# A change to a kernel

A Trainium2 kernel in raw Bass. Each change is traced through the code before it is run; then its result is given, and at the end why.

## The inputs

From the reference program:

~~~python
D_MODEL = 1024
BATCH = 1
SEQ = 512
DEPTH = 2
GRID_W = 64
CTX_LEN = 256
N_MIXERS = 4
GROUP_WIDTH = D_MODEL // N_MIXERS
D_MIX = N_MIXERS * GROUP_WIDTH
HEAD_DIM = 64
BLOCK = 128
ROPE_THETA = 10000.0
EPS = 1e-6
NEG_INF = -1e30
N_MOD = 6
A_HEADS = GROUP_WIDTH // HEAD_DIM
A_KV_HEADS = 2
WINDOW = 128
POOL_SIZES = (2, 4, 8, 16)
POOL_GROUP = GROUP_WIDTH // len(POOL_SIZES)
C_NOPE = 64
C_ROPE = 32
C_V = 64
C_HEADS = GROUP_WIDTH // C_V
C_Q_RANK = D_MODEL // 4
C_KV_RANK = D_MODEL // 8
D_HEADS = GROUP_WIDTH // HEAD_DIM
D_KV_HEADS = 2
D_FF = -(-(8 * D_MODEL) // (3 * 256)) * 256
IN_WIDTHS = (A_HEADS * HEAD_DIM, A_KV_HEADS * HEAD_DIM, A_KV_HEADS * HEAD_DIM,
             GROUP_WIDTH,
             C_Q_RANK, C_KV_RANK, C_ROPE,
             D_HEADS * HEAD_DIM, D_KV_HEADS * HEAD_DIM, D_KV_HEADS * HEAD_DIM)
IN_SPLITS = tuple(int(v) for v in np.cumsum(IN_WIDTHS)[:-1])
IN_WIDTH = int(sum(IN_WIDTHS))
_drawn_inputs = setup_inputs
def setup_inputs(seed: int = 0) -> dict:
    key = jax.random.key(seed)
    ks = jax.random.split(key, 23)
    f32 = jnp.float32
    L, D = DEPTH, D_MODEL
    def nrm(k, shape, scale):
        return jax.random.normal(k, shape, f32) * scale
    def gain(k, shape):
        return 1.0 + 0.02 * jax.random.normal(k, shape, f32)
    return {
        'x': nrm(ks[0], (BATCH, SEQ, D), 1.0),
        'c': nrm(ks[1], (BATCH, D), 1.0),
        'ctx': nrm(ks[2], (BATCH, CTX_LEN, D), 1.0),
        'c_ctx': nrm(ks[3], (D,), 1.0),
        'w_ada': nrm(ks[4], (L, D, N_MOD * D), 0.5 * D ** -0.5),
        'b_ada': nrm(ks[5], (L, N_MOD * D), 0.02),
        'g_pre1': gain(ks[6], (L, D)),
        'g_post1': gain(ks[7], (L, D)),
        'w_in': nrm(ks[8], (L, D, IN_WIDTH), D ** -0.5),
        'a_sink': nrm(ks[9], (L, A_HEADS), 1.0),
        'pool_w': nrm(ks[10], (L, len(POOL_SIZES), POOL_GROUP, POOL_GROUP), POOL_GROUP ** -0.5),
        'pool_scale': gain(ks[11], (L, GROUP_WIDTH)),
        'c_gq': gain(ks[12], (L, C_Q_RANK)),
        'c_wuq': nrm(ks[13], (L, C_Q_RANK, C_HEADS * (C_NOPE + C_ROPE)), C_Q_RANK ** -0.5),
        'c_gkv': gain(ks[14], (L, C_KV_RANK)),
        'c_wukv': nrm(ks[15], (L, C_KV_RANK, C_HEADS * (C_NOPE + C_V)), C_KV_RANK ** -0.5),
        'd_gq': gain(ks[16], (L, HEAD_DIM)),
        'd_gk': gain(ks[17], (L, HEAD_DIM)),
        'w_out': nrm(ks[18], (L, D_MIX, D), D_MIX ** -0.5),
        'g_pre2': gain(ks[19], (L, D)),
        'g_post2': gain(ks[20], (L, D)),
        'w_gu': nrm(ks[21], (L, D, 2 * D_FF), D ** -0.5),
        'w_down': nrm(ks[22], (L, D_FF, D), D_FF ** -0.5),
    }
def setup_inputs(seed=0):
    import zlib
    import numpy as np
    out = dict(_drawn_inputs(seed))
    spreads = {}
    factors = {'g_pre1': 7.058,
     'g_post1': 6.791,
     'a_sink': 8.0,
     'pool_scale': 7.3,
     'c_gq': 8.0,
     'c_gkv': 8.0,
     'd_gq': 8.0,
     'd_gk': 8.0,
     'g_pre2': 5.314,
     'g_post2': 7.2}
    for name, (base, spread) in spreads.items():
        noise = np.random.default_rng([zlib.crc32(name.encode()), seed]).standard_normal(out[name].shape)
        drawn = base * np.exp(spread * noise) if base else spread * noise
        out[name] = jnp.asarray(drawn.astype(out[name].dtype))
    for name, factor in factors.items():
        out[name] = (out[name] * factor).astype(out[name].dtype)
    return out
~~~

## The kernel

This version passes the check below. Parts that the changes do not touch are left out, as marked.

~~~python
from contextlib import ExitStack
import concourse.bass as bass
from concourse import mybir
F32 = mybir.dt.float32
F32R = mybir.dt.float32r
BF16 = mybir.dt.bfloat16
ALU = mybir.AluOpType
ACT = mybir.ActivationFunctionType
AX = mybir.AxisListType
LAYERS = 2
P = 128
D = 1024
DC = D // P
CTX, LAT = 256, 512
TOK = CTX + LAT
NB = TOK // P
CB = CTX // P
FF = 2816
FG = (8, 8, 6)
N_IN, N_OUT = 14, DC
TILES = N_IN + N_OUT + sum(2 * j + DC for j in FG)
(VA, VD, CQ0, CQ1, CKV, KR, QD0, QD1, KD, QA0, QA1, KA, UB0, UB1) = range(N_IN)
EPS = 1e-6
PAD = 8
PW = PAD + CTX + 2 * PAD + LAT + PAD
# ... lines 26 to 50 left out
AUX = ([("sum", "pre1"), ("bc", "pre1"), ("sum", "cq"), ("bc", "cq"), ("sum", "ckv"), ("bc", "ckv"),
        ("sum", "qd0")] + [("lq", h) for h in range(4)] + [("bc", "qd0"), ("sum", "qd1")]
       + [("lk", h) for h in range(4)] + [("lv", 0), ("lv", 1), ("sum", "kd"), ("bc", "qd1"), ("bc", "kd")])
AUX2 = [("sum", "post1"), ("bc", "post1"), ("sum", "pre2"), ("bc", "pre2")]
AUX3 = [("sum", "post2"), ("bc", "post2")]
NORMS = ["pre1", "cq", "ckv", "qd0", "qd1", "kd", "post1", "pre2", "post2"]
def query_blocks(l):
    return list(range(CB if l == LAYERS - 1 else 0, NB))
def query_range(l, h, kb):
    t0 = CTX if l == LAYERS - 1 else 0
    if kb < CB:
        return t0, TOK
    if HEADS[h][0] != "A":
        return CTX, TOK
    j = kb - CB
    return CTX + P * max(j - 1, 0), CTX + P * min(j + 2, LAT // P)
def key_spans(h, b):
    if b < CB:
        return [(0, 0, CTX, [])]
# ... lines 70 to 72 left out
    spans = [(0, 0, CTX, [])]
    for j in range(first, end, 2):
        n = min(2, end - j)
        masks = [(CTX + (jj - first) * P, "before" if jj < b else "after") for jj in range(j, j + n) if jj != b]
        spans.append((CTX + (j - first) * P, j * P, n * P, masks))
# ... lines 78 to 81 left out
def product_order(l):
# ... lines 83 to 88 left out
    order += [(("tile", l, i), i % 2) for i in range(N_IN)]
# ... lines 90 to 100 left out
    order += [(("tile", l, N_IN + m), m % 2) for m in range(N_OUT)] + alternate(AUX2)
    order += [(("tile", l, N_IN + N_OUT + f), f % 4) for f in range(TILES - N_IN - N_OUT)]
# ... lines 103 to 113 left out
def build(nc, x_t, cond, cond_t, ada_first, ada_t, stream, params, wuq_t, wukv_t, pool_w, consts, consts_b, rope_t, out_t):
    ctx = ExitStack()
    with ctx:
# ... lines 117 to 148 left out
        QK = sb("QK", [P, 20, TOK])
# ... lines 150 to 198 left out
        hi_made, split_done = sem("hi_made"), sem("split_done")
# ... lines 200 to 208 left out
        scaled, hi_ready, lo_ready = sem("scaled"), sem("hi_ready"), sem("lo_ready")
# ... lines 210 to 213 left out
        v_ones, last_ones = sem("v_ones"), sem("last_ones")
# ... lines 215 to 219 left out
        head_done = sem("head_done")
        x_new = sem("x_new")
        prod_step = sem("prod_step")
        silu_free = sem("silu_free")
        ada_copied = sem("ada_copied")
        act_hi_made = sem("act_hi_made")
        out_done = sem("out_done")
        def filled(eng, key):
            if key[0] == "tile":
                eng.wait_ge(tile_done, key[1] * TILES + key[2] + 1)
            else:
                eng.wait_ge(aux_done, AUXN[key])
        def read(eng, key):
            slot, use = PLAN[key]
            eng.wait_ge(read_out[slot], use + 1)
        def pt(key):
            return ps[PLAN[key][0]]
        def reads(key):
            return read_out[PLAN[key][0]]
        def nid(l, name):
            return l * len(NORMS) + NORMS.index(name)
        def streams(t0):
            return [(slice(CTX, TOK), 0)] + ([(slice(0, CTX), 1)] if t0 == 0 else [])
        def t0_of(l, name):
            return CTX if l == LAYERS - 1 and name in ("qd0", "qd1", "cq", "post1", "pre2", "post2") else 0
        def heads_in(name):
            return 2 if name in ("qd0", "qd1", "kd") else 1
        def scratch(c):
            return work[:, c, 0:TOK]
        RAW = {"cq": [QK[:, 0, :], QK[:, 1, :]], "ckv": [QK[:, 2, :]],
               "qd0": [QK[:, 9, :]], "qd1": [QK[:, 11, :]], "kd": [QK[:, 19, :]]}
        SQ = {"cq": [0, 1], "ckv": [2], "qd0": [0], "qd1": [1], "kd": [2]}
        MEAN = {"pre1": 0, "post1": 0, "pre2": 0, "post2": 0, "cq": 1, "ckv": 2, "qd0": 3, "qd1": 3, "kd": 3}
        B_ROW = {name: 0 if name == "kd" else 3 for name in NORMS}
        SWAP_ROW = (4, 1)
        def sq_count(l, name, n):
            return (4 * l + ("pre1", "post1", "pre2", "post2").index(name)) * DC + n
        def rope_count(l, n):
            return 2 * (6 * l + n)
        def norm_scaled(l, name, n):
            per = [("pre1", DC), ("cq", 2), ("ckv", 1), ("qd0", 1), ("qd1", 1), ("kd", 1), ("pre2", DC)]
            total = l * sum(k for _, k in per)
            for who, k in per:
                if who == name:
                    return total + n
                total += k
        COEFS = 4 * LAYERS
        EARLY = {2: 0, N_IN + 2: 1, N_IN + N_OUT + 2: 1}
        block = ctx.enter_context(nc.Block())
        @block.sync
        def _(sp):
            sp.dma_start(kf[:, :], consts).then_inc(consts_in, 16)
            sp.dma_start(kb16[:, :, :], consts_b).then_inc(consts_in, 16)
            sp.dma_start(par[:, :, :], params).then_inc(consts_in, 16)
            sp.dma_start(silu_t[:, :, :], cond_t).then_inc(cond_t_in, 16)
            def first_scale_weights(i):
                sp.dma_start(ada_w[:, i:i + 2, :, :], ada_first[:, i:i + 2]).then_inc(ada_first_in[i], 16)
# ... lines 277 to 288 stand in the diff
                sp.dma_start(poolw[:, :, :], pool_w[l]).then_inc(lora_in, 16)
                sp.dma_start(rope_tab[:, :, :], rope_t).then_inc(lora_in, 16)
            for l in range(LAYERS):
                base = l * TILES
                if l == 0:
                    for n in range(2):
                        sp.dma_start(w_raw[:, n, :, :], stream[n]).then_inc(raw_in[n], 16)
                    lowrank_weights(0)
                with sp.Fori(0, TILES // 2 - 1) as i:
                    for n in range(2):
                        sp.wait_ge(split_done, i * 2 + (base + n + 1))
                        sp.dma_start(w_raw[:, n, :, :], stream[i * 2 + (base + n + 2)]).then_inc(raw_in[n], 16)
                if l + 1 < LAYERS:
                    for n in range(2):
                        sp.wait_ge(split_done, base + TILES - 1 + n)
                        sp.dma_start(w_raw[:, n, :, :], stream[base + TILES + n]).then_inc(raw_in[n], 16)
                    sp.wait_ge(tile_done, base + TILES)
                    sp.wait_ge(x_new, (2 * l + 2) * DC)
                    sp.wait_ge(ada_used, 2 * (LAYERS * ADA - DC))
                    lowrank_weights(l + 1)
            for c in range(0, DC, 2):
                sp.wait_ge(x_new, (2 * LAYERS - 1) * DC + c + 2)
                sp.dma_start(out_t[:, c:c + 2, :], xT[:, c:c + 2, CTX:TOK]).then_inc(out_done, 16)
            sp.wait_ge(out_done, 16 * (DC // 2))
        @block.gpsimd
        def _(pool):
            def split_early(l, i):
                n, slot, e = l * TILES + i, i % 2, EARLY[i]
                pool.wait_ge(raw_in[slot], 16 * (n // 2 + 1))
                nc.gpsimd.tensor_scalar(early_hi[e][:, :, :], w_raw[:, slot, :, :], 0.0, 1.0,
                                        ALU.add, ALU.mult).then_inc(hi_made, 1)
                nc.gpsimd.nop().then_inc(slot_free, 1)
                pool.wait_ge(hi_made, n + 1)
                nc.gpsimd.tensor_tensor(early_lo[e][:, :, :], w_raw[:, slot, :, :],
                                        early_hi[e][:, :, :].bitcast(F32), ALU.subtract).then_inc(split_done, 1)
            def split_one(l, i):
                n = l * TILES + i
                split(n, i % 2, 16 * (n // 2 + 1), n - 1)
            def split(n, slot, round_, used_tiles):
                pool.wait_ge(raw_in[slot], round_)
                if used_tiles is not None:
                    pool.wait_ge(tile_done, used_tiles)
                    pool.wait_ge(slot_free, n - 1)
                    nc.gpsimd.tensor_tensor(tick[:, 1:2], tick[:, 0:1], tick[:, 0:1],
                                            ALU.add).then_inc(slot_free, 1)
                nc.gpsimd.tensor_scalar(w_hi[:, slot, :, :], w_raw[:, slot, :, :], 0.0, 1.0,
                                        ALU.add, ALU.mult).then_inc(hi_made, 1)
                pool.wait_ge(hi_made, n + 1)
                nc.gpsimd.tensor_tensor(w_lo[:, slot, :, :], w_raw[:, slot, :, :],
                                        w_hi[:, slot, :, :].bitcast(F32), ALU.subtract).then_inc(split_done, 1)
            def link(ins):
                steps[0] += 1
                ins.then_inc(pool_step, 1)
                pool.wait_ge(pool_step, steps[0])
            def windows(l):
                a, b = windows_ab[:, 0, :], windows_ab[:, 1, :]
                for c in range(2):
                    u = work[:, 3, :] if c == 0 else work[:, 2, :]
                    pool.wait_ge(pads, 2 * l + c + 1)
                    read(pool, ("tile", l, UB0 + c))
                    if c == 1:
                        pool.wait_ge(ypool_f, 2 * l + 1)
                    lo, hi = 0, PW
                    rows = slice(0, P)
                    prev, cur = u, a
                    for s, (left, right) in enumerate([(-1, 0), (-1, 1), (-2, 2), (-4, 4)][:2 * c + 2]):
                        lo, hi = lo - left, hi - right
                        if s == 2 * c + 1:
                            link(nc.gpsimd.tensor_copy(cur[0:64, lo:hi], prev[0:64, lo:hi]))
                            rows = slice(64, P)
                        link(nc.gpsimd.tensor_tensor(cur[rows, lo:hi], prev[rows, lo + left:hi + left],
                                                     prev[rows, lo + right:hi + right], ALU.add))
                        prev, cur = cur, (b if cur is a else a)
                    nc.gpsimd.nop().then_inc(pooled, 1)
            pool_sums = [0]
            def add_squares(l, name):
                t0 = t0_of(l, name)
                total = work[:, 2, t0:TOK]
                for c in range(1, DC - 2):
                    pool.wait_ge(sq_ready, sq_count(l, name, c + 1))
                    if c > 1:
                        pool.wait_ge(pool_sum, pool_sums[0])
                    nc.gpsimd.tensor_tensor(total, total, work[:, c % 2, t0:TOK], ALU.add).then_inc(pool_sum, 1)
                    pool_sums[0] += 1
            nc.gpsimd.memset(tick[:, :], 0.0).then_inc(slot_free, 1)
            steps = [0]
            add_squares(0, "pre1")
            for n in range(2):
                split(n, n, 16, None)
            for l in range(LAYERS):
                base = l * TILES
                def splits(first, end):
                    with pool.Fori(first // 2, end // 2) as i:
                        for n in range(2):
                            split(i * 2 + (base + n), n, i * 16 + 16 * (base // 2 + 1), i * 2 + (base + n - 1))
                if l:
                    splits(0, 2)
                    add_squares(l, "pre1")
                if l == 0:
                    pool.wait_ge(ada_used, 2 * ADA_FIRST)
                    pool.wait_ge(aux_done, AUXN[("ada", 0)])
                else:
                    pool.wait_ge(x_new, 2 * l * DC)
                    pool.wait_ge(ada_used, 2 * (LAYERS * ADA - DC))
                split_early(l, 2)
                split_one(l, 3)
                if l == 0:
# ... lines 396 to 404 stand in the diff
                split_one(l, N_IN + 3)
                splits(N_IN + 4, N_IN + N_OUT + 2)
                add_squares(l, "pre2")
                pool.wait_ge(tile_done, l * TILES + N_IN + 3)
                split_early(l, N_IN + N_OUT + 2)
                split_one(l, N_IN + N_OUT + 3)
                splits(N_IN + N_OUT + 4, TILES)
        @block.scalar
        def _(act):
            steps = [0]
            sums = [0]
            squares = [0]
            def link(ins):
                steps[0] += 1
                ins.then_inc(act_step, 1)
                act.wait_ge(act_step, steps[0])
            def act_square(out, in_):
                nc.scalar.activation(out, in_, ACT.Square).then_inc(sq_ready, 1)
            def squares_of(l, name, src, ready):
                t0 = t0_of(l, name)
                added, count = (sum_step, sums) if name == "post2" else (pool_sum, pool_sums)
                for c in range(DC):
                    ready(c)
                    if c == 0:
                        if squares[0]:
                            act.wait_ge(aux_done, last_sum[0])
                        dst = work[:, 2, t0:TOK]
                    else:
                        if c > 2:
                            act.wait_ge(added, count[0] + c - 2)
                        dst = work[:, c % 2, t0:TOK]
                    act_square(dst, src[:, c, t0:TOK])
                    squares[0] += 1
                sums[0] += DC - 1 if name == "post2" else 2
                pool_sums[0] += 0 if name == "post2" else DC - 3
                last_sum[0] = AUXN[("sum", l, name)]
            last_sum = [0]
            pool_sums = [0]
            def scale_y(l, name, which, chunks):
                t0 = t0_of(l, name)
                for c in chunks:
                    for cols, s in streams(t0):
                        nc.scalar.activation(y[:, c, cols], y[:, c, cols], ACT.Copy,
                                             scale=coef[:, l, which, c, s:s + 1]).then_inc(y_scaled, 1)
            def rms(l, name, meanwhile=None):
                key = ("sum", l, name)
                nh = heads_in(name)
                b0 = t0_of(l, name) // P
                if nh == 1 and name not in ("cq", "ckv"):
                    link(nc.scalar.activation(warm[:, :], eps[:, :], ACT.Sqrt))
                filled(act, key)
                nc.scalar.activation(stat[:, 0, b0 * nh:NB * nh], pt(key)[:, b0 * nh:NB * nh], ACT.Sqrt,
                                     bias=eps[:, 0:1]).then_inc(reads(key), 1)
                act.wait_ge(rstd_ready, nid(l, name) + 1)
                if name == "kd":
                    act.wait_ge(aux_done, AUXN[("sum", l, "qd0")])
                else:
# ... lines 462 to 469 left out
            def shifts(l, name, which):
                t0 = t0_of(l, name)
                norm = 2 * l + (name == "pre2")
                for c in range(DC):
                    act.wait_ge(scaled, norm_scaled(l, name, c + 1))
# ... lines 475 to 487 left out
            def swap_halves(src, dst_even, dst_odd, off, has_ctx, ready):
                ready()
                if has_ctx:
                    for q, dst in ((0, dst_even), (64, dst_odd)):
                        nc.scalar.activation(dst[0:64, 0:CTX], src[q:q + 64, 0:CTX],
                                             ACT.Copy).then_inc(swapped, 1)
                if ropes[0] > 2:
                    act.wait_ge(roped, ropes[0] - 2)
                row = SWAP_ROW[ropes[0] // 2 % 2]
                ropes[0] += 2
                for q in range(4):
                    nc.scalar.activation(work[32 * (q ^ 1):32 * (q ^ 1) + 32, row, 0:LAT],
                                         src[32 * q:32 * q + 32, off:off + LAT], ACT.Copy).then_inc(swapped, 1)
            act.wait_ge(dve_step, 1)
            act.wait_ge(cond_t_in, 16)
            nc.scalar.activation(silu_t[:, :, :], silu_t[:, :, :], ACT.Silu).then_inc(silu_done, 1)
            for l in range(LAYERS):
                last = l == LAYERS - 1
                if l == 0:
                    def x_ready(c):
                        act.wait_ge(x_in[c // 4], 16)
                        if c == 4:
                            act.wait_ge(cond_in, 16)
                            nc.scalar.activation(cond0[:, :, :], cond0[:, :, :], ACT.Silu).then_inc(silu_done, 1)
                            act.wait_ge(silu_done, 2)
                            act.dma_start(silu_rows, cond0[0:1, :, :]).then_inc(silu_saved, 16)
                    squares_of(l, "pre1", xT, x_ready)
                else:
                    squares_of(l, "pre1", xT, lambda c: act.wait_ge(x_new, (2 * l - 1) * DC + c + 1))
                rms(l, "pre1")
                shifts(l, "pre1", 0)
                act.wait_ge(silu_saved, 16)
                for i, b0, b1 in ((VA, 0, 4), (VD, 4, NB)):
                    key = ("tile", l, i)
                    filled(act, key)
                    nc.scalar.activation(
                        V[:, b0:b1, 0:4, 64:P],
                        pt(key)[:, 0:256 * (b1 - b0)].rearrange("p (b h d) -> p b h d", h=4, d=64),
                        ACT.Copy).then_inc(reads(key), 1)
                if l:
                    act.wait_ge(aux_done, AUXN[("sum", l, "pre1")])
                raw_and_square(l, CQ0, "cq", 0)
                raw_and_square(l, CQ1, "cq", 1)
                raw_and_square(l, CKV, "ckv", 0)
                rms(l, "cq")
                key = ("tile", l, KR)
                filled(act, key)
                nc.scalar.activation(QK[64:96, 14, :], pt(key)[0:32, 0:TOK], ACT.Copy).then_inc(reads(key), 1)
                rms(l, "ckv")
                act.wait_ge(aux_done, AUXN[("sum", l, "cq")])
                raw_and_square(l, QD0, "qd0", 0)
                for h in range(3):
                    act.wait_ge(krope_ready, l + 1)
                    nc.scalar.activation(QK[64:96, 15 + h, :], QK[64:96, 14, :], ACT.Copy).then_inc(krope_spread, 1)
                raw_and_square(l, QD1, "qd1", 0)
                rms(l, "qd0")
                tq = CTX if last else 0
                for h in range(4):
                    key = ("lq", l, h)
                    filled(act, key)
                    nc.scalar.activation(QK[0:96, 4 + h, tq:TOK], pt(key)[0:96, 0:TOK - tq],
# ... lines 549 to 556 stand in the diff
                    filled(act, key)
                    nc.scalar.activation(QK[0:64, 14 + h, :], pt(key)[0:64, 0:TOK],
                                         ACT.Copy).then_inc(reads(key), 1)
                for c in range(2):
                    key = ("lv", l, c)
                    filled(act, key)
                    b0, b1 = (0, 4) if c == 0 else (4, NB)
                    nc.scalar.activation(
# ... lines 565 to 570 stand in the diff
                    off = 0 if last and i != KA else CTX
                    if i == QA0:
                        act.wait_ge(aux_done, AUXN[("lv", l, 1)])
                    swap_halves(pt(key), QK[:, even, :], QK[:, even + 1, :], off, off == CTX,
                                lambda: filled(act, key))
                swap_tile(QA0, 0)
                swap_halves(QK[:, 11, :], QK[:, 10, :], QK[:, 11, :], CTX, False,
                            lambda: act.wait_ge(scaled, norm_scaled(l, "qd1", 1)))
                swap_halves(QK[:, 19, :], QK[:, 18, :], QK[:, 19, :], CTX, False,
                            lambda: act.wait_ge(scaled, norm_scaled(l, "kd", 1)))
                swap_tile(QA1, 2)
                swap_tile(KA, 12)
                for c in range(2):
                    key = ("tile", l, UB0 + c)
                    dst = work[:, 3 if c == 0 else 2, :]
                    filled(act, key)
                    if c == 0:
                        act.wait_ge(aux_done, AUXN[("bc", l, "kd")])
                    act.wait_ge(pads, 2 * l + c + 1)
                    if not last:
                        link(nc.scalar.activation(dst[:, PAD:PAD + CTX], pt(key)[:, 0:CTX], ACT.Copy))
                    nc.scalar.activation(dst[:, 3 * PAD + CTX:3 * PAD + TOK], pt(key)[:, CTX - tq:TOK - tq],
                                         ACT.Copy).then_inc(reads(key), 1)
                n_q = TOK - tq
                def negmax_row(h):
                    kind, q, _, _, rows, _ = HEADS[h]
                    key = ("negm", l, h)
                    filled(act, key)
                    ins = nc.scalar.activation(QK[rows:rows + 1, q, tq:TOK], pt(key)[rows:rows + 1, 0:n_q], ACT.Copy)
                    if kind == "A":
                        link(ins)
                        act.wait_ge(head_done, l * NH // 2 + 2)
                        half = slice(64 * (h % 2), 64 * (h % 2) + 64)
                        s = PSINK + h - (NH - 4)
                        ins = nc.scalar.activation(work[half, 2 + h // 2 % 2, 0:n_q], pt(key)[half, 0:n_q], ACT.Exp,
                                                   bias=par[half, l, s:s + 1], scale=SCALE[kind])
                    ins.then_inc(reads(key), 1)
                def mid_load(n):
                    if n < ADA_MID:
                        if n >= MID_SLOTS:
                            act.wait_ge(ada_used, 2 * (ADA_FIRST + n - MID_SLOTS + 1))
                        act.dma_start(ada_mid[:, n % MID_SLOTS, :], ada_t[ADA_FIRST + n]
                                      ).then_inc(ada_mid_in[n % MID_SLOTS], 16)
                negmax_row(0)
                loaded = 0
                for h in range(NH):
                    kind = HEADS[h][0]
                    for j, kb in enumerate(KEYS):
                        u = (l * NH + h) * len(KEYS) + j
                        key = ("s", l, h, j)
                        a, b = query_range(l, h, kb)
                        filled(act, key)
                        if u >= 2:
                            act.wait_ge(pv_done, u - 1)
                        nc.scalar.activation(work[:, j % 2, a:b], pt(key)[:, a - tq:b - tq], ACT.Exp,
                                             scale=SCALE[kind]).then_inc(reads(key), 1)
# ... lines 627 to 648 left out
                for c in range(DC):
                    key = ("tile", l, N_IN + c)
# ... lines 651 to 675 left out
                f0 = N_IN + N_OUT
                for g, ng in enumerate(FG):
                    with act.Fori(0, ng // 2) as i:
                        for e in range(2):
# ... lines 680 to 682 left out
                            act.wait_ge(tile_done, i * 4 + (l * TILES + f0 + 2 * e + 1))
# ... lines 684 to 689 left out
                    if g == 0:
                        with act.Fori(0, DC // 4) as i:
                            for m in range(4):
                                if l == 0:
                                    ada_load(groups, i, m)
                                act.wait_ge(tile_done, i * 4 + (l * TILES + f0 + m + 1))
# ... lines 696 to 702 left out
                squares_of(l, "post2", y, lambda c: read(act, ("tile", l, TILES - DC + c)))
# ... lines 704 to 708 left out
        def _(dve):
# ... lines 710 to 742 left out
            def reciprocal(l, name):
                nh = heads_in(name)
                b0 = t0_of(l, name) // P
                read(dve, ("sum", l, name))
                nc.vector.reciprocal(stat[:, 1, b0 * nh:NB * nh],
                                     stat[:, 0, b0 * nh:NB * nh]).then_inc(rstd_ready, 1)
            def modulate(l, name, which):
# ... lines 750 to 762 left out
                for c in range(DC):
# ... lines 764 to 774 left out
                    ins.then_inc(scaled, 1)
# ... lines 776 to 804 left out
            def apply_norm(l, name, gain):
# ... lines 806 to 808 left out
                for c, raw in enumerate(RAW[name]):
                    nc.vector.scalar_tensor_tensor(
                        out=raw[:, t0:TOK], in0=raw[:, t0:TOK], scalar=par[:, l, gain + c:gain + c + 1],
                        in1=pt(key)[:, 0:TOK - t0], op0=ALU.mult, op1=ALU.mult).then_inc(scaled, 1)
                dve.wait_ge(scaled, norm_scaled(l, name, len(RAW[name])))
                dve.nop().then_inc(reads(key), 1)
            def rope(src, dst_even, dst_odd, off, has_ctx, key=None):
# ... lines 816 to 825 left out
                if key is None:
                    for q, dst in ((0, dst_even), (64, dst_odd)):
                        if src_ctx[0]:
                            link(nc.vector.tensor_copy(dst[0:64, 0:CTX], src[q:q + 64, 0:CTX]))
                for q, dst in ((0, dst_even), (64, dst_odd)):
                    nc.vector.tensor_tensor(dst[0:64, CTX:TOK], work[q:q + 64, 5, 0:LAT],
                                            work[q:q + 64, row, 0:LAT], ALU.add).then_inc(roped, 1)
            src_ctx = [True]
            def rope_c(tile):
                x = QK[64:96, tile, CTX:TOK]
# ... lines 836 to 851 left out
                                                   scalar=plus, in1=g, op0=ALU.add, op1=ALU.mult
                                                   ).then_inc(coef_ready, 1)
                    coefs[0] += 1
                dve.wait_ge(coef_ready, coefs[0])
            scrap = work[:, 4:6, :].rearrange("p a b -> p (a b)")[:, 0:D]
            def dot(weights, cond, s, out, after, scrap):
                if after is not None:
                    dve.wait_ge(ada_used, after)
                nc.vector.tensor_tensor_reduce(weights if s else scrap, weights, cond[:, s, :], 1.0, 0.0,
                                               ALU.mult, ALU.add, out).then_inc(ada_used, 1)
            link(nc.vector.memset(eps[:, :], EPS))
            dve.nop().then_inc(silu_free, 1)
            dve.nop().then_inc(silu_free, 1)
            dve.wait_ge(consts_in, 48)
            link(nc.vector.tensor_scalar(sink8[:, :, :], par[:, :, PSINK:PSINK + 4], -1.0 / SCALE["A"], None, ALU.mult))
            dve.wait_ge(silu_done, 2)
            for n in range(ADA_FIRST):
                if n == 3:
                    add_last_squares(0, "pre1")
                if n % 2 == 0:
                    dve.wait_ge(ada_first_in[n + 1], 16)
                for s in range(2):
                    dot(ada_rows[:, n, :], cond0, s, mod[:, n, s:s + 1], 2 * n + s or None, scrap)
                if n == ADA_FIRST - 3:
                    reciprocal(0, "pre1")
            dve.wait_ge(ada_used, 2 * ADA_FIRST)
            add_bias(0, 0, ADA_FIRST)
            for l in range(LAYERS):
                last = l == LAYERS - 1
                tq = CTX if last else 0
                n_q = TOK - tq
                if l:
                    add_last_squares(l, "pre1")
                    reciprocal(l, "pre1")
                if l == 0:
                    key = ("ada", 0)
                    filled(dve, key)
                    add_bias(0, DC, 2 * DC, pt(key)[:, 0:2 * DC].rearrange("p (m s) -> p m s", s=2))
                    dve.nop().then_inc(reads(key), 1)
                    coefficients(0, [0])
                modulate(l, "pre1", 0)
                release(("bc", l, "pre1"))
                dve.wait_ge(lora_in, 16 * 4 * (l + 1))
                reciprocal(l, "cq")
                reciprocal(l, "ckv")
                apply_norm(l, "cq", PGQ)
                read(dve, ("tile", l, KR))
                rope_c(14).then_inc(krope_ready, 1)
                apply_norm(l, "ckv", PGKV)
                reciprocal(l, "qd0")
                for h in range(4):
                    read(dve, ("lq", l, h))
                    if h == 0:
                        dve.wait_ge(krope_ready, l + 1)
                    else:
                        dve.wait_ge(qc_roped, 4 * l + h)
                    rope_c(4 + h).then_inc(qc_roped, 1)
# ... lines 909 to 916 stand in the diff
                    _, q, k, _, rows, _ = HEADS[h]
                    if h:
                        dve.wait_ge(aux_done, AUXN[("max", l, h - 1, NB - 1)])
                    nc.vector.tensor_copy(cast_q[0:rows, tq:TOK], QK[0:rows, q, tq:TOK]).then_inc(casts, 1)
                    nc.vector.tensor_copy(cast_k[0:rows, :], QK[0:rows, k, :]).then_inc(casts, 1)
                def rope_tile(n, i, even):
                    key = ("tile", l, i)
                    off = 0 if last and i != KA else CTX
                    dve.wait_ge(roped, rope_count(l, n))
                    rope(pt(key), QK[:, even, :], QK[:, even + 1, :], off, off == CTX, key)
                apply_norm(l, "qd1", PDGQ)
                apply_norm(l, "kd", PDGK)
                rope_tile(1, QA0, 0)
                dve.wait_ge(roped, rope_count(l, 2))
                rope(QK[:, 11, :], QK[:, 10, :], QK[:, 11, :], CTX, False)
                src_ctx[0] = True
                dve.wait_ge(roped, rope_count(l, 3))
                rope(QK[:, 19, :], QK[:, 18, :], QK[:, 19, :], CTX, False)
                dve.wait_ge(roped, rope_count(l, 4))
                read(dve, ("lk", l, 3))
                dve.wait_ge(krope_spread, 3 * (l + 1))
                cast(0)
                rope_tile(4, QA1, 2)
                rope_tile(5, KA, 12)
                dve.wait_ge(roped, rope_count(l, 6))
                nc.vector.memset(QK[64:65, 19, :], 1.0).then_inc(last_ones, 1)
                for c in range(2):
                    u = work[:, 3 if c == 0 else 2, :]
                    dve.wait_ge(aux_done, AUXN[("bc", l, "kd")])
                    link(nc.vector.memset(u[:, 0:PAD], 0.0))
                    link(nc.vector.memset(u[:, PAD + CTX:3 * PAD + CTX], 0.0))
                    nc.vector.memset(u[:, PW - PAD:PW], 0.0).then_inc(pads, 1)
                def mid_dots(chunks):
                    for n in range(mids[0], mids[0] + chunks):
                        dve.wait_ge(ada_mid_in[n % MID_SLOTS], 16 * (n // MID_SLOTS + 1))
                        for s in range(2):
                            dot(ada_mid[:, n % MID_SLOTS, :], cond_mid, s, mod[:, 2 * DC + n, s:s + 1],
                                2 * (ADA_FIRST + n) + s, mid_scrap[:, :])
                    mids[0] += chunks
                def maxima(h, between=()):
                    kind = HEADS[h][0]
                    between = iter(between)
                    if l or h:
                        dve.wait_ge(diag_ready, l * NH + h)
                    for b in query_blocks(l):
                        key = ("max", l, h, b)
                        filled(dve, key)
                        nc.vector.tensor_reduce(negmax[:, b:b + 1], pt(key)[:, 0:keys_read(h, b)], AX.X, ALU.max,
                                                negate=True).then_inc(reads(key), 1)
                        next(between, None)
                    for _ in between:
                        pass
                    read(dve, key)
                    b0 = tq // P
                    if kind == "A":
                        s = h - (NH - 4)
                        link(nc.vector.tensor_scalar(negmax[:, b0:NB], negmax[:, b0:NB], sink8[:, l, s:s + 1], None,
# ... lines 974 to 980 left out
                def finish(h):
# ... lines 982 to 986 left out
                    link(nc.vector.reciprocal(den, den))
# ... lines 988 to 998 left out
                for h in range(NH):
# ... lines 1000 to 1009 left out
                    if h < 2:
                        for c in (h,):
# ... lines 1012 to 1014 left out
                            for e, at in enumerate((PAD, CTX, 3 * PAD + CTX, 2 * PAD + TOK)):
# ... lines 1016 to 1045 left out
                reciprocal(l, "post1")
                residual(l, "post1")
                add_last_squares(l, "pre2")
                reciprocal(l, "pre2")
# ... lines 1050 to 1052 left out
                f0 = N_IN + N_OUT
# ... lines 1054 to 1066 left out
                for g, ng in enumerate(FG):
                    with dve.Fori(0, ng // 2) as i:
                        if l == 0:
                            ada_group(groups, i)
                        for e in range(2):
                            dve.wait_ge(tile_done, i * 4 + (l * TILES + f0 + 2 * e + 2))
# ... lines 1073 to 1093 left out
                    if g:
                        for m in range(4):
                            dve.wait_ge(read_out[m], PLAN[("tile", l, f0 - 2 * ng - 4 + m)][1] + 1)
                        if g == 1:
                            with dve.Fori(0, DC // 4) as i:
                                for m in range(4):
                                    dve.wait_ge(tile_done, i * 4 + (l * TILES + f0 + m + 1))
# ... lines 1101 to 1123 left out
                reciprocal(l, "post2")
                residual(l, "post2")
        @block.tensor
        def _(pe):
# ... lines 1128 to 1148 left out
            def project(l, i, t0, width=P, ready=None):
                key = ("tile", l, i)
                n = l * TILES + i
                dst = claim(key)
                pe.wait_ge(split_done, n + 1)
# ... lines 1154 to 1159 left out
            def project_values(l, ready):
                n = l * TILES + VA
                low, high = claim(("tile", l, VA)), claim(("tile", l, VD))
                pe.wait_ge(split_done, n + 2)
# ... lines 1164 to 1214 left out
            for l in range(LAYERS):
                last = l == LAYERS - 1
                tq = CTX if last else 0
# ... lines 1218 to 1240 left out
                sums(l, "qd0", SQ["qd0"])
                pe.wait_ge(scaled, norm_scaled(l, "cq", 2))
                pe.wait_ge(lora_in, 16 * 4 * (l + 1))
                for h in range(4):
                    dst = claim(("lq", l, h))
                    for c in range(2):
                        for cols, toks in pieces(tq, TOK, tq):
                            mm = pe.matmul(dst[0:96, cols], wuq[:, c, h * 96:(h + 1) * 96], QK[:, c, toks],
# ... lines 1249 to 1251 left out
                spread(l, "qd0")
                read(pe, ("tile", l, QD1))
                sums(l, "qd1", SQ["qd1"])
                pe.wait_ge(scaled, norm_scaled(l, "ckv", 1))
                for h in range(4):
                    dst = claim(("lk", l, h))
                    for cols, toks in pieces(0, TOK, 0):
                        mm = pe.matmul(dst[0:64, cols], wukv[:, h * P:h * P + 64], QK[:, 2, toks],
                                       start=True, stop=True)
                    mm.then_inc(aux_done, 1)
                for c in range(2):
                    dst = claim(("lv", l, c))
                    for b in range(4 * c, min(4 * c + 4, NB)):
                        mm = pe.matmul(dst[:, (b - 4 * c) * 256:(b - 4 * c + 1) * 256], QK[:, 2, b * P:(b + 1) * P],
# ... lines 1266 to 1271 left out
                spread(l, "qd1")
# ... lines 1273 to 1300 left out
                def scores(h, j):
# ... lines 1302 to 1308 left out
                    if kind == "A" and kb >= CB:
                        masks = [(t, m) for t, m in (((kb - 1) * P, upper16), ((kb + 1) * P, lower16))
                                 if a <= t < b and t != kb * P and t >= CTX]
                    for cols, toks in pieces(a, b, tq):
                        inside = [(t, m) for t, m in masks if toks.start <= t < toks.stop]
                        mm = pe.matmul(dst[:, cols], QK[0:rows + 1, k, kb * P:(kb + 1) * P],
                                       QK[0:rows + 1, q, toks], start=True, stop=not inside,
# ... lines 1316 to 1343 left out
                for h in range(NH):
# ... lines 1345 to 1355 left out
                    if h == 1:
                        for c in range(2):
# ... lines 1358 to 1361 left out
                            if tq:
                                runs = [(slice(0, LAT), 3 * PAD + CTX)]
                            else:
                                runs = [(slice(0, CTX), PAD), (slice(CTX, 512), 3 * PAD + CTX),
# ... lines 1366 to 1370 left out
                pe.wait_ge(split_done, l * TILES + N_IN + 2)
                dsts = [claim(("tile", l, N_IN + m)) for m in range(2)]
# ... lines 1373 to 1379 left out
                for m in range(2, N_OUT):
                    project(l, N_IN + m, tq)
                read(pe, ("tile", l, N_IN + N_OUT - 1))
# ... lines 1383 to 1387 left out
                f0 = N_IN + N_OUT
                pairs = 0
                for g, ng in enumerate(FG):
                    first = 0
                    if g == 0:
                        first = 1
                        pe.wait_ge(split_done, l * TILES + f0 + 2)
# ... lines 1395 to 1403 left out
                    with pe.Fori(first, ng // 2) as i:
                        for m in range(4):
                            use = PLAN[("tile", l, f0 + m)][1]
                            pe.wait_ge(read_out[m], i + use)
                            pe.wait_ge(split_done, i * 4 + (l * TILES + f0 + m + 1))
# ... lines 1409 to 1413 left out
                    with pe.Fori(0, DC // 4) as i:
                        for m in range(4):
                            use = PLAN[("tile", l, f0 + m)][1]
                            pe.wait_ge(read_out[m], i + use)
                            pe.wait_ge(split_done, i * 4 + (l * TILES + f0 + m + 1))
# ... lines 1419 to 1425 left out
def constants(np, bf16):
# ... lines 1427 to 1436 left out
    for at, half in ((RHD, 32), (RC, 16)):
# ... lines 1438 to 1444 left out
    for c in range(2):
        for half, size in enumerate(((2, 4), (8, 16))[c]):
            rows = slice(64 * half, 64 * half + 64)
            k[rows, KINV + c] = 1 / size
            for e, (n, first) in enumerate(((CTX, 0), (CTX, CTX - PAD), (LAT, 0), (LAT, LAT - PAD))):
# ... lines 1450 to 1460 left out
def layout(np, bf16, v):
# ... lines 1462 to 1471 left out
    parts = [tiles(w[:, :, cols[i]:cols[i] + P]) for i in range(N_IN)]
# ... lines 1473 to 1480 left out
    stream = np.concatenate(parts, axis=1).reshape(L * TILES, P, DC, P)
# ... lines 1482 to 1521 left out
~~~

## The check

Each version is built for the chip and then run in the instruction-level simulator with its race detector on. The run must end, and the outputs must be finite and agree with the reference within bounds. A version can fail by a data race, a semaphore race, a deadlock, NaN or inf, wrong values, a read of memory that it has not written, or a refusal by the build. The simulator fills memory that was never written with NaN and refuses most reads of bytes that still belong to an earlier tile. The race detector takes semaphore waits and drains, with what follows from them, as order. Queue order serves between TensorE's matmuls and transposes, except in the row-tile case below; on another engine it does not order a compute instruction's write after an earlier compute instruction's read, whatever the distance. It also counts as data races, when nothing orders them, two engines on one PSUM bank and 32-partition quadrant, reads included; two matmuls from different row tiles of one tiling mode into one bank and quadrant; and two Pool instructions in which different Q7 cores both read or both write the same 16 partitions, the cores being counted from each operand's start partition. A wait on an engine's compute instruction covers its earlier compute instructions. Most reads of SBUF or PSUM bytes last written under another tensor's name are refused, padding included.

## Change 1, to the kernel above

~~~diff
--- before.py
+++ after.py
@@ -277,12 +277,13 @@
             first_scale_weights(0)
             for c in range(0, DC, 4):
                 sp.dma_start(xT[:, c:c + 4, :], x_t[:, c:c + 4, :]).then_inc(x_in[c // 4], 16)
+            first_scale_weights(2)
             sp.dma_start(cond0[:, :, :], cond.partition_broadcast(P)).then_inc(cond_in, 16)
             for i in range(0, DC, 2):
-                if i:
-                    first_scale_weights(i)
                 sp.dma_start(ada_rows[:, i:i + 2, :], ada_t[i:i + 2].rearrange("m p d -> p m d")
                              ).then_inc(ada_first_in[i + 1], 16)
+                if i + 4 < DC:
+                    first_scale_weights(i + 4)
             def lowrank_weights(l):
                 sp.dma_start(wuq[:, :, :], wuq_t[l]).then_inc(lora_in, 16)
                 sp.dma_start(wukv[:, :], wukv_t[l]).then_inc(lora_in, 16)
@@ -396,9 +397,11 @@
                     pool.wait_ge(silu_saved, 16)
                 for n, part in enumerate((V[:, :, :, 0:64], QK[64:65, 12:14, :], QK[64:65, 18, :],
                                           QK[96:97, 14:18, :])):
+                    split_one(l, 4 + n)
+                    pool.wait_ge(split_done, l * TILES + 4 + n + 1)
                     nc.gpsimd.memset(part, 1.0).then_inc(v_ones, 1)
                     pool.wait_ge(v_ones, 4 * l + n + 1)
-                splits(4, N_IN + 2)
+                splits(8, N_IN + 2)
                 windows(l)
                 pool.wait_ge(ypool_f, 2 * l + 2)
                 split_early(l, N_IN + 2)
@@ -549,8 +552,6 @@
                                          ACT.Copy).then_inc(reads(key), 1)
                 act.wait_ge(aux_done, AUXN[("sum", l, "ckv")])
                 raw_and_square(l, KD, "kd", 0)
-                swap_halves(QK[:, 9, :], QK[:, 8, :], QK[:, 9, :], CTX, False,
-                            lambda: act.wait_ge(scaled, norm_scaled(l, "qd0", 1)))
                 rms(l, "qd1")
                 for h in range(4):
                     key = ("lk", l, h)
@@ -565,6 +566,8 @@
                         V[:, b0:b1, 4:8, 64:P],
                         pt(key)[:, 0:256 * (b1 - b0)].rearrange("p (b h d) -> p b h d", h=4, d=64),
                         ACT.Copy).then_inc(reads(key), 1)
+                swap_halves(QK[:, 9, :], QK[:, 8, :], QK[:, 9, :], CTX, False,
+                            lambda: act.wait_ge(scaled, norm_scaled(l, "qd0", 1)))
                 rms(l, "kd")
                 def swap_tile(i, even):
                     key = ("tile", l, i)
@@ -909,8 +912,8 @@
                 dve.wait_ge(qc_roped, 4 * l + 4)
                 apply_norm(l, "qd0", PDGQ)
                 src_ctx[0] = not last
+                reciprocal(l, "qd1")
                 rope(QK[:, 9, :], QK[:, 8, :], QK[:, 9, :], CTX, False)
-                reciprocal(l, "qd1")
                 reciprocal(l, "kd")
                 cast_q, cast_k = cast_rows[:, 0, :], cast_rows[:, 1, :]
                 def cast(h):
~~~

### Trace

1. The hunks in order.
 - Sync: `first_scale_weights(2)` moves ahead of `cond0`; later weight loads follow the row loads (`ada_w`, `ada_rows`, `ada_first_in`).
 - Pool: tiles 4..7 are split one by one, each before one of the four ones memsets, with a new wait on `split_done`; `splits` begins at 8.
 - ACT: the `swap_halves` of QK tile 9 moves from before `rms(l, "qd1")` to after the "lv" copies.
 - DVE: `reciprocal(l, "qd1")` moves ahead of the qd0 `rope` (`stat`, `rstd_ready`).

2. Sync. Are all loads still issued, once? Weights: 0, then 2, then from `if i + 4 < DC` with DC = 8: i=0 gives 4, i=2 gives 6, i=4 and i=6 give none. Rows: 0, 2, 4, 6. Semaphores 0, 2, 4, 6 take weights and 1, 3, 5, 7 take rows, each raised once by 16. No wait sits among these loads, so the order cannot block, and each consumer still has its own semaphore.

3. Pool counts, l=0. `split_one(0, 4)` gives n=4, slot 0, round 16*(4//2+1)=48, `tile_done` >= 3, `slot_free` >= 3. The old loop at i=2 gave 32+16=48 and 3. `slot_free` stands at 1 from `tick`, 2 from the early nop, 3 from split 3, so the wait is met. n=7: round 64, `tile_done` >= 6. For l=1, base is 90: n=94, round 16*48; the loop gave 32+16*46, equal. `splits(8, 16)` runs i=4..7, tiles 8..15. Every tile is split once.

4. New wait: `pool.wait_ge(split_done, l * TILES + 4 + n + 1)`. Each split raises it once, so after tile 4 it is 5, and the wait asks 5; after tile 7 it is 8 for 8. All printed increments are on Pool, in the sequence held by `hi_made`. The wait is satisfiable.

5. Pool cores. Could a memset starting at partition 64 or 96 collide with a split over 128 partitions? The Trainium skill's GPSIMD page says consecutive Pool instructions do not act as a barrier between cores. Here the split finishes through `split_done` before each memset, and `v_ones` >= 4*l+n+1 is awaited before the next split. Both sides are fenced, including memset 3 before `splits(8, ...)`.

6. Does the later memset starve anyone? Memset 3 now follows `tile_done` >= 6, tiles 0..5. A cycle needs something before KR to wait on `v_ones`. The printed ACT path to KR (V copies, CQ, CKV) and the DVE path have no such wait; some PE lines are left out. V columns 0:64 and rows 64 and 96 of the named QK tiles do not overlap the copies to 64:P, rows 0:64 or rows 64:96. For l=1 the `x_new` wait precedes everything.

7. ACT and DVE cycle. ACT now runs rms qd1, lk, lv, swap qd0, rms kd. DVE runs apply qd0, reciprocal qd1, rope qd0, reciprocal kd. With the old DVE order, rms qd1 would wait for a reciprocal behind a rope that waits for the swap. The moved reciprocal needs only `read(("sum", l, "qd1"))`, raised by ACT's Sqrt before its wait. Rope then waits for a swap that needs lk and lv; PE supplies these after `scaled` for ckv, already past. Rms kd waits for reciprocal kd, after rope, whose swap is already issued. No cycle; `rstd_ready` order remains qd1, kd.

8. Lost ordering: the swap's `scaled` wait formerly stood ahead of rms qd1. Rows: `B_ROW` is 3 for both qd0 and qd1, so can rms qd1 overwrite row 3 while PE's `spread(l, "qd0")` reads it? Part of `rms` is left out, but `filled(act, key)` waits for "sum" qd1, which PE issues after `spread(l, "qd0")`; the Trainium skill's TensorE page says matmuls complete in program order. Covered.

9. `stat`: reciprocal qd1 writes `stat[:, 1]` after the qd1 Sqrt is read out, which covers ACT's qd0 readers. ACT's kd Sqrt follows its wait for qd1's reciprocal. Ordered both ways.

10. Swap rows. The qd0 swap is still first per layer: `ropes` 0 gives row 4; at l=1, 12//2%2=0 gives row 4 with `roped` >= 10. QA0 takes row 1 after "lv" 1, which follows the qd1 sums on row 1. The qd1 swap waits `roped` >= 2. In-place writes to tile 9 follow the swap by the rope's unmoved code.

11. Forecast. No fault is found. The riskiest access is the delayed swap and rope against rms qd1, closed by the moved `reciprocal(l, "qd1")`; a residual doubt is an unseen `v_ones` wait. The version is expected to pass.

Verdict before the run: it passes the check (chance of passing: 88 in 100).

### Result

The version passed the check.

## Why change 1 passed

A near version failed with a data race:

~~~text
RaceCondition: Serialization hazard (Pool instruction with Q7 core 4 writing SBUF partitions 64-79 then Pool instruction with Q7 core 0 writing SBUF partitions 64-79): the earlier instruction is Pool instruction #27 and engine Pool is only synchronized with Pool instructions through #26 when the current instruction issues; two Q7 cores both reading, or both writing, the same 16 SBUF partitions at the same time can corrupt data and hang the Pool engine (seen on trn2 hardware). Make the Pool engine wait for the earlier instruction's completion before it issues the current one.
Earlier instruction:
[cut]
~~~

From that version to this one:

~~~diff
--- before.py
+++ after.py
@@ -278,10 +278,11 @@
             for c in range(0, DC, 4):
                 sp.dma_start(xT[:, c:c + 4, :], x_t[:, c:c + 4, :]).then_inc(x_in[c // 4], 16)
+            first_scale_weights(2)
             sp.dma_start(cond0[:, :, :], cond.partition_broadcast(P)).then_inc(cond_in, 16)
             for i in range(0, DC, 2):
-                if i:
-                    first_scale_weights(i)
                 sp.dma_start(ada_rows[:, i:i + 2, :], ada_t[i:i + 2].rearrange("m p d -> p m d")
                              ).then_inc(ada_first_in[i + 1], 16)
+                if i + 4 < DC:
+                    first_scale_weights(i + 4)
             def lowrank_weights(l):
                 sp.dma_start(wuq[:, :, :], wuq_t[l]).then_inc(lora_in, 16)
@@ -398,4 +399,5 @@
                                           QK[96:97, 14:18, :])):
                     split_one(l, 4 + n)
+                    pool.wait_ge(split_done, l * TILES + 4 + n + 1)
                     nc.gpsimd.memset(part, 1.0).then_inc(v_ones, 1)
                     pool.wait_ge(v_ones, 4 * l + n + 1)
~~~

The new Pool order alternates 128-partition splits with memsets, and three of the four memsets start at partition 64 or 96. The Q7 cores are counted from each operand's start partition, so partitions 64-79 belong to core 4 in a split but to core 0 in a memset of `QK[64:65, 12:14, :]`. The GPSIMD page says queue order does not hold one core behind another.

In the passing version `pool.wait_ge(split_done, l * TILES + 4 + n + 1)` makes Pool wait for the `w_lo` subtract, the split's last write, before the memset. The `v_ones` wait covers the way back to the next split.

The near version lacked the first wait. After a split only `hi_made` had been awaited, which covers the `w_hi` write and not `w_lo`. The message says the same: core 4 of #27 writes 64-79, Pool is synchronized only through #26, and core 0 then writes 64-79. The pair is likely the `w_lo` write of tile 5 and that memset, since the first memset, on `V`, starts at partition 0. The rule comes from the message. The counts hold too: tile 4 brings `split_done` to 5, as the wait asks.

On a chip. No chip run of this version is shown, and a pass in the simulator leaves that open.

The trace in hindsight. The forecast was right, and step 5 decided it: it asked whether a memset from partition 64 or 96 can collide with a 128-partition split, and closed that with `split_done` one way and `v_ones` the other. It did not say that cores are counted from the operand's start, which is what makes the collision. Step 6 is false in "the `x_new` wait precedes everything": for l=1, `splits(0, 2)` and `add_squares(l, "pre1")` come first; the wait does precede the memsets. Step 11 names the delayed swap as the riskiest access, where the near version broke at the memset. Steps 6 and 8 rested partly on left-out lines; the passing run settles the unseen `v_ones` doubt for the simulator.

To carry over. When Pool instructions with different start partitions are interleaved, check that each waits on the completion of the previous one's last write, not on an earlier step of the same helper such as `hi_made`.
